# A change to a kernel

A Trainium2 kernel in raw Bass. Each change is traced through the code before it is run; then its result is given, and at the end why.

## The inputs

From the reference program:

~~~python
D_MODEL = 1024
BATCH = 1
SEQ = 512
DEPTH = 1
MEM_LEN = 256
H_MEM = 4
MEM_HD = 128
MEM_WIDTH = H_MEM * MEM_HD
Q_BLOCK = 128
H_MLA = 8
MLA_NOPE = 64
MLA_ROPE = 32
MLA_V = 64
Q_LORA = 384
KV_LORA = 256
ROPE_THETA = 10000.0
MLA_WIDTH = H_MLA * MLA_V
H_FOX = 8
FOX_HD = 64
FOX_WIDTH = H_FOX * FOX_HD
MIX_WIDTH = MLA_WIDTH + FOX_WIDTH
IN_SIZES = (Q_LORA, KV_LORA, MLA_ROPE, FOX_WIDTH, FOX_WIDTH, FOX_WIDTH, H_FOX)
IN_COLS = Q_LORA + KV_LORA + MLA_ROPE + 3 * FOX_WIDTH + H_FOX
D_FF = -(-(8 * D_MODEL) // (3 * 256)) * 256
EPS = 1e-6
kernel_name = "hymba_style_mla_fox_hybrid"
_drawn_inputs = setup_inputs
def setup_inputs(seed: int = 0) -> dict:
    key = jax.random.key(seed)
    ks = jax.random.split(key, 24)
    def dense(k, shape, fan_in):
        return jax.random.normal(k, shape, jnp.float32) * (fan_in ** -0.5)
    def gain(k, shape):
        return 1.0 + 0.02 * jax.random.normal(k, shape, jnp.float32)
    return {
        "x": jax.random.normal(ks[0], (BATCH, SEQ, D_MODEL), jnp.float32),
        "mem": jax.random.normal(ks[1], (BATCH, MEM_LEN, D_MODEL), jnp.float32),
        "mix_norm_g": gain(ks[2], (DEPTH, D_MODEL)),
        "w_in": dense(ks[3], (DEPTH, D_MODEL, IN_COLS), D_MODEL),
        "cq_norm_g": gain(ks[4], (DEPTH, Q_LORA)),
        "ckv_norm_g": gain(ks[5], (DEPTH, KV_LORA)),
        "w_uq": dense(ks[6], (DEPTH, Q_LORA, H_MLA * (MLA_NOPE + MLA_ROPE)), Q_LORA),
        "w_ukv": dense(ks[7], (DEPTH, KV_LORA, H_MLA * (MLA_NOPE + MLA_V)), KV_LORA),
        "forget_bias": jax.random.uniform(ks[8], (DEPTH, H_FOX), jnp.float32, 2.0, 6.0),
        "mla_out_g": gain(ks[9], (DEPTH, MLA_WIDTH)),
        "fox_out_g": gain(ks[10], (DEPTH, FOX_WIDTH)),
        "w_out": dense(ks[11], (DEPTH, MIX_WIDTH, D_MODEL), MIX_WIDTH),
        "mem_q_norm_g": gain(ks[12], (DEPTH, D_MODEL)),
        "mem_kv_norm_g": gain(ks[13], (DEPTH, D_MODEL)),
        "w_mq": dense(ks[14], (DEPTH, D_MODEL, MEM_WIDTH), D_MODEL),
        "w_mkv": dense(ks[15], (DEPTH, D_MODEL, 2 * MEM_WIDTH), D_MODEL),
        "w_mo": dense(ks[16], (DEPTH, MEM_WIDTH, D_MODEL), MEM_WIDTH),
        "ffn_norm_g": gain(ks[17], (DEPTH, D_MODEL)),
        "w_gate": dense(ks[18], (DEPTH, D_MODEL, D_FF), D_MODEL),
        "w_up": dense(ks[19], (DEPTH, D_MODEL, D_FF), D_MODEL),
        "w_down": dense(ks[20], (DEPTH, D_FF, D_MODEL), D_FF),
        "final_norm_g": gain(ks[21], (D_MODEL,)),
    }
def setup_inputs(seed=0):
    import zlib
    import numpy as np
    out = dict(_drawn_inputs(seed))
    spreads = {}
    factors = {'cq_norm_g': 5.555,
     'ckv_norm_g': 3.524,
     'mla_out_g': 5.284,
     'fox_out_g': 5.096,
     'mem_q_norm_g': 8.0,
     'mem_kv_norm_g': 8.0,
     'ffn_norm_g': 5.162,
     'final_norm_g': 2.74}
    for name, (base, spread) in spreads.items():
        noise = np.random.default_rng([zlib.crc32(name.encode()), seed]).standard_normal(out[name].shape)
        drawn = base * np.exp(spread * noise) if base else spread * noise
        out[name] = __import__('jax').numpy.asarray(drawn.astype(out[name].dtype))
    for name, factor in factors.items():
        out[name] = (out[name] * factor).astype(out[name].dtype)
    return out
~~~

## The kernel

This version passes the check below. Parts that the changes do not touch are left out, as marked.

~~~python
from contextlib import ExitStack
import numpy as np
import concourse.bass as bass
from concourse import mybir
F32 = mybir.dt.float32
F32R = mybir.dt.float32r
BF16 = mybir.dt.bfloat16
ALU = mybir.AluOpType
ACT = mybir.ActivationFunctionType
AX = mybir.AxisListType
P = 128
D = 1024
SEQ = 512
MEM = 256
NT = SEQ // P
NM = MEM // P
KD = D // P
NH = 8
HD = 64
ROPE = 32
QK = HD + ROPE
Q_LORA = 384
KV_LORA = 256
CQ, CKV = Q_LORA // P, KV_LORA // P
H_MEM = 4
MEM_HD = 128
D_FF = 2816
NF = D_FF // P
# ... lines 29 to 34 stand in the diff
FOX_SCALE = float(HD) ** -0.5
MEM_SCALE = float(MEM_HD) ** -0.5
MASKED = 1e30
P_OFF = [0, 128, 384, 768]
# ... lines 39 to 55 stand in the diff
        self.hi_turns = [0] * 8
        self.use = {}
    def add(self, key, bank, split=False):
        self.turns[bank] += 1
        if split:
            self.hi_turns[bank] += 1
        self.use[key] = (bank, self.turns[bank], self.hi_turns[bank])
def plan_banks():
    bk = Banks()
    for t in range(NT):
        for half in range(2):
# ... lines 67 to 77 left out
    def attention(heads):
        first, last = heads[0], heads[-1]
# ... lines 80 to 85 stand in the diff
            pt_turn[0] += 1
        def qkt(g):
            bk.add(("QT", g), 4, True)
# ... lines 89 to 95 stand in the diff
            scores(g, 3)
            scores(g, 2)
# ... lines 98 to 116 stand in the diff
    attention(list(range(NH)))
    bk.add(("cssq",), 7)
    bk.add(("ssq", 0), 6)
# ... lines 120 to 137 stand in the diff
        for half in range(2):
            bk.add(("h1T", t, half), (2 * t + half + 2) % 8, True)
# ... lines 140 to 153 left out
        for half in range(2):
# ... lines 155 to 162 left out
def build(nc, a, out):
    use = plan_banks()
    with ExitStack() as ctx:
# ... lines 166 to 178 left out
        ident = sb("ident", [P, P])
        ident_bf = sb("ident_bf", [P, P], BF16)
        mask_bf = sb("mask_bf", [P, P], BF16)
# ... lines 182 to 202 left out
        neg_max = sb("neg_max", [P, 2 * NH, NT])
        row_sum = sb("row_sum", [P, 2 * NH, NT])
        row_inv = sb("row_inv", [P, 2 * NH, NT])
        resid_flat = resid[:, :, :].rearrange("p t n -> p (t n)")
# ... lines 207 to 213 left out
        mem_row = resid_flat[:, 2560:3584]
# ... lines 215 to 222 left out
        def region(start, *dims):
            n = int(np.prod(dims))
            ap = arena[:, start:start + n]
            if len(dims) == 2:
                ap = ap.rearrange("p (a b) -> p a b", a=dims[0])
            return ap
        qt_hi, qt_lo, kt_hi, kt_lo = (region(i * 1024, 2, HALF) for i in range(4))
# ... lines 230 to 232 left out
        vf_hi, vf_lo = region(14336, NT, HALF), region(16384, NT, HALF)
# ... lines 234 to 240 stand in the diff
        mp_hi, mp_lo = region(18432, 4, HALF), region(20480, 4, HALF)
        mo_hi, mo_lo = region(14336, H_MEM, HALF), region(16384, H_MEM, HALF)
        ht_hi, ht_lo = region(0, NF, HALF), region(NF * HALF, NF, HALF)
        bank = [ctx.enter_context(nc.psum_tensor(f"bank{i}", [P, HALF], F32)) for i in range(8)]
        bank_full = [sem(f"bank_full{i}") for i in range(8)]
        bank_hi = [sem(f"bank_hi{i}") for i in range(8)]
        bank_free = [sem(f"bank_free{i}") for i in range(8)]
# ... lines 248 to 251 left out
        mem_loaded = [sem(f"mem_loaded{m}") for m in range(NM)]
# ... lines 253 to 261 left out
        xn_ready = sem("xn_ready")
# ... lines 263 to 266 left out
        max_ready = sem("max_ready")
        exp_done = sem("exp_done")
        inv_ready = sem("inv_ready")
# ... lines 270 to 276 left out
        silu_done = sem("silu_done")
        h_done = sem("h_done")
        h_hi_done = sem("h_hi_done")
        h_lo_done = sem("h_lo_done")
# ... lines 281 to 307 left out
        for stage in range(4):
# ... lines 309 to 336 left out
        for stage in range(4):
# ... lines 338 to 361 left out
        N_X, N_CQ, N_CKV, N_OUT, N_MEM, N_H1, N_H2, N_H3 = 0, 4, 8, 12, 20, 22, 26, 30
        def ssq_step(col):
            return col + 1 if col < N_CQ else col - 15
        def norm_step(col):
            if col < N_CQ:
                return col + 1
# ... lines 368 to 373 stand in the diff
        @block.sync
        def _(sp):
            def load_slab(n):
                key, pieces = slabs[n]
                slot = n % RAW
                if n >= RAW:
                    sp.wait_ge(w_lo_done, n - RAW + 1)
                for kk, width, c0, c1, src in pieces:
# ... lines 382 to 385 left out
                    sp.dma_start(dst, src).then_inc(w_loaded[slot], 16)
# ... lines 387 to 434 left out
        def _(pool):
# ... lines 436 to 453 left out
            def make_rstd(col, width, dim):
                if N_CQ <= col < N_MEM:
                    b, n, _ = use[("cssq",) if col < N_OUT else ("ssq", (col - N_OUT) // 4)]
                    pool.wait_ge(bank_free[b], n)
                else:
                    pool.wait_ge(ssq_ready, ssq_step(col))
                c = slice(col, col + width)
                link(pool.tensor_scalar(msq[:, c], ssq[:, c], 1.0 / dim, EPS, ALU.mult, ALU.add))
                pool.tensor_tensor(rstd[:, c], msq[:, c], neg_half[:, 0:width], ALU.pow).then_inc(rstd_ready, 1)
            for t in range(NT):
                make_rstd(N_X + t, 1, D)
            pool.wait_ge(xn_ready, XN_X + NT)
            for t in range(2, NT):
                b, turn, _ = use[("xT", t, 1)]
                pool.wait_ge(bank_full[b], turn)
            link(pool.memset(nat[:, :], 0.0))
# ... lines 470 to 477 stand in the diff
            def add_squares(g):
# ... lines 479 to 486 left out
            def add_latent_squares(c):
                if c in (0, CQ):
                    return
                pool.wait_ge(lat_sq_ready, c + 1)
                if c > 1:
                    pool.wait_ge(lat_sq_added, 1)
                if c > CQ:
                    pool.wait_ge(lat_sq_added, 2)
                acc = lat_acc[:, 0 if c < CQ else 1, :]
                pool.tensor_tensor(acc, acc, lat_tmp, ALU.add).then_inc(lat_sq_added, 1)
# ... lines 497 to 506 stand in the diff
                            add_latent_squares(name[1])
# ... lines 508 to 521 stand in the diff
        @block.scalar
        def _(act):
            chain = [0]
            def full(key):
                b, n, _ = use[key]
                act.wait_ge(bank_full[b], n)
                return b
            def take_hi(key, dst, rows_=slice(0, P), cols=slice(0, HALF), scale=1.0, view=None):
                b = full(key)
                src = bank[b][rows_, cols]
                if view:
                    src = view(src)
                act.activation(dst, src, ACT.Copy, scale=scale).then_inc(bank_hi[b], 1)
            def summed(key):
                b, n, _ = use[key]
                act.wait_ge(bank_free[b], n)
            def split_slab(n):
# ... lines 539 to 543 left out
                    act.wait_ge(*released[n - SPLIT])
# ... lines 545 to 554 stand in the diff
            for t in range(NT):
# ... lines 556 to 578 left out
            act.activation(fl[:, :, :], fe[:, :, :], ACT.Ln, bias=1.0).then_inc(forget_l, 1)
# ... lines 580 to 582 left out
            for t in range(NT):
                b = full(("qf", t))
                act.activation(nat_q[:, t, :, 0:HD], bank[b][:, :].rearrange("p (h c) -> p h c", h=NH), ACT.Copy,
                               scale=-FOX_SCALE).then_inc(bank_free[b], 1)
            for k in range(0, KD, 2):
                eat(("kf", k))
            for t in range(NT):
                b = full(("kf", t))
                act.activation(nat_k[:, t, :, 0:HD], bank[b][:, :].rearrange("p (h c) -> p h c", h=NH),
# ... lines 592 to 603 stand in the diff
            def attention(first, last, o_hi):
                def qk_hi(g):
                    take_hi(("QT", g), qt_hi[0:QK, g % 2, :], rows_=slice(0, QK))
                    take_hi(("KT", g), kt_hi[0:QK, g % 2, :], rows_=slice(0, QK))
                def head_out(g):
# ... lines 609 to 611 left out
                    act.wait_ge(bank_full[b], n)
# ... lines 613 to 618 left out
                    act.activation(o_hi[r, pair, :], bank[b][r, :], ACT.Copy,
# ... lines 620 to 629 stand in the diff
                            return
                        c = name[1]
                        fam = 0 if c < CQ else 1
                        if c in (2, CQ + 1):
                            act.wait_ge(lat_sq_added, 1 if c == 2 else 2)
                        act.activation(lat_acc[:, fam, :] if c in (0, CQ) else lat_tmp, bank[b][:, :],
                                       ACT.Square).then_inc(lat_sq_ready, 1)
# ... lines 637 to 660 stand in the diff
            def take_ssq(fam):
                b = full(("ssq", fam))
                act.activation(ssq[:, N_OUT + 4 * fam:N_OUT + 4 * fam + 4], bank[b][:, 0:4],
                               ACT.Copy).then_inc(bank_free[b], 1)
# ... lines 665 to 667 left out
            act.activation(ssq[:, N_CQ:N_CQ + 8], bank[b][:, 0:8], ACT.Copy).then_inc(bank_free[b], 1)
# ... lines 669 to 672 left out
            for t in range(NT):
                for n in range(2):
                    b = full(("uq", t, n))
                    act.activation(nat_q[:, t, 4 * n:4 * n + 4, 0:HD],
                                   bank[b][:, 0:384].rearrange("p (h c) -> p h c", h=4)[:, :, 0:HD], ACT.Copy,
# ... lines 678 to 687 stand in the diff
                    b = full(("ukv", t, n))
                    kv = bank[b][:, :].rearrange("p (h s c) -> p h s c", h=4, s=2)
                    kv_scale = rstd[:, N_CKV + t:N_CKV + t + 1]
                    act.activation(nat_k[:, t, 4 * n:4 * n + 4, 0:HD], kv[:, :, 0, :], ACT.Copy,
# ... lines 692 to 704 stand in the diff
                if t < NM:
                    eat(("mv", 2 * t))
# ... lines 707 to 764 left out
        def _(dve):
# ... lines 766 to 770 left out
            def take_lo(key, dst, hi, rows_=slice(0, P), cols=slice(0, HALF), scale=None, view=None):
                b, n, m = use[key]
                dve.wait_ge(bank_hi[b], m)
                src = bank[b][rows_, cols]
                if view:
                    src = view(src)
                if scale is None:
                    dve.tensor_tensor(dst, src, hi.bitcast(F32), ALU.subtract).then_inc(bank_free[b], 1)
                else:
                    dve.scalar_tensor_tensor(dst, src, scale, hi.bitcast(F32), ALU.mult,
                                             ALU.subtract).then_inc(bank_free[b], 1)
# ... lines 782 to 788 left out
            def eat(key):
                if number[key] >= 1:
                    split_slab(number[key] + 1)
# ... lines 792 to 801 stand in the diff
                if t == 1:
# ... lines 803 to 835 left out
            dve.wait_ge(bank_full[b], n)
# ... lines 837 to 839 left out
            dve.tensor_copy(nat_k[:, :, :, HD + 1], cum).then_inc(bank_free[b], 1)
            for k in range(0, KD, 2):
                eat(("kf", k))
# ... lines 843 to 854 stand in the diff
            def attention(first, last, o_hi, o_lo):
                def qk_lo(g):
                    r = slice(0, QK)
                    take_lo(("QT", g), qt_lo[r, g % 2, :], qt_hi[r, g % 2, :], rows_=r)
                    take_lo(("KT", g), kt_lo[r, g % 2, :], kt_hi[r, g % 2, :], rows_=r)
                def head_out(g):
                    r = slice(HD * (g % 2), HD * (g % 2) + HD)
                    c = (g % NH) // 2
# ... lines 863 to 872 stand in the diff
                        else:
                            take_lo(name, ct_lo[:, c, :], ct_hi[:, c, :], scale=g_lat[:, c:c + 1])
                qk_lo(first)
# ... lines 876 to 901 stand in the diff
            def norm_memory(m):
                for h in range(2):
                    s = slice(h * HALF, (h + 1) * HALF)
                    norm_rows(mem_row[:, s], mem_row[:, s], N_MEM + m, g_memkv[h]).then_inc(xn_ready, 1)
            attention(0, NH - 1, of_hi, of_lo)
            b, n, _ = use[("KT", NH - 1)]
            dve.wait_ge(bank_full[b], n)
# ... lines 909 to 913 left out
            for t in range(NT):
                for n in range(2):
                    b, _, _ = use[("uq", t, n)]
                    dve.wait_ge(nope_taken, 2 * t + n + 1)
                    if t or n:
                        before, turn, _ = use[("uq", t, 0) if n else ("uq", t - 1, 1)]
                        dve.wait_ge(bank_free[before], turn)
                    src = bank[b][:, 0:384].rearrange("p (h c) -> p h c", h=4)[:, :, HD:QK]
# ... lines 922 to 926 left out
                    dve.tensor_tensor(dst[:, :, 16:32], ra[:, :, 16:32], rb[:, :, 0:16],
# ... lines 928 to 936 stand in the diff
                    s = slice(256 * n, 256 * n + 256)
                    take_lo(("ukv", t, n), vm_lo[:, t, s].rearrange("p (h c) -> p h c", h=4),
# ... lines 939 to 952 stand in the diff
                    b, n, _ = use[("out", stage, t)]
                    if stage >= 2:
                        before, turn, _ = use[("out", stage - 2, t)]
                        dve.wait_ge(bank_free[before], turn)
                    dve.wait_ge(bank_full[b], n)
                    dve.scalar_tensor_tensor(resid[:, t, s], bank[b][:, :],
                                             rstd[:, N_OUT + 4 * fam + t:N_OUT + 4 * fam + t + 1], resid[:, t, s],
                                             ALU.mult, ALU.add).then_inc(bank_free[b], 1)
# ... lines 961 to 1046 left out
        def _(pe):
            def claim(key):
                b, n, _ = use[key]
                if n > 1:
                    pe.wait_ge(bank_free[b], n - 1)
                return b
            def ready(key):
                b, n, _ = use[key]
                pe.wait_ge(bank_free[b], n)
            def product(dst, a_hi, a_lo, b_hi, b_lo, first, last):
                pe.matmul(dst, a_hi, b_hi, start=first, stop=False, skip_group_check=True)
                pe.matmul(dst, a_hi, b_lo, start=False, stop=False, skip_group_check=True)
# ... lines 1059 to 1071 stand in the diff
                for s, key in enumerate(keys):
                    slab_ready(key)
                    for t in range(NT):
                        if s == 0 and tile_ready:
                            tile_ready(t)
                        for n in range(halves):
                            okey = out_key(t, n)
                            b = claim(okey) if s == 0 else use[okey][0]
                            for k in range(per):
                                c = chunks[s * per + k]
                                ts = slice(t * P, (t + 1) * P)
                                wh, wl = split_of(key, k, n * cols, (n + 1) * cols)
                                mm = product(bank[b][:, 0:cols], lhs_hi[:, c, ts], lhs_lo[:, c, ts], wh, wl,
                                             s == 0 and k == 0, s == len(keys) - 1 and k == per - 1)
                            last = t == NT - 1 and n == halves - 1
                            if s == len(keys) - 1:
                                mm.then_inc(bank_full[b], 1)
                            elif last:
                                mm.then_inc(w_used, 1)
                    if s == 0 and after_first:
                        after_first()
# ... lines 1093 to 1131 left out
            def attention(first, last, v_hi, v_lo):
                def qk_transposes(g):
                    h = g % NH
                    for name, src in (("QT", nat_q), ("KT", nat_k)):
                        b = claim((name, g))
# ... lines 1137 to 1153 stand in the diff
                    b = claim(("PT", g, part))
# ... lines 1155 to 1159 left out
                    mm.then_inc(bank_full[b], 1)
                def values(g):
# ... lines 1162 to 1170 left out
                    mm.then_inc(bank_full[b], 1)
                plan = fitted(first // NH)
                def fit(g, slot):
# ... lines 1174 to 1179 stand in the diff
                        if name == ("mk", 0):
# ... lines 1181 to 1186 left out
                    if quarter == 3:
                        mm.then_inc(bank_full[use[name][0]], 1)
# ... lines 1189 to 1214 stand in the diff
                                   start=True, stop=True)
                return mm
            def sum_squares(fam):
                b = claim(("ssq", fam))
                pe.wait_ge(sq_added, 3 * (fam + 1))
                sum_over_features(b, 0, sq_acc).then_inc(bank_full[b], 1)
# ... lines 1221 to 1228 left out
            pe.wait_ge(lat_sq_ready, NC_LAT)
            pe.wait_ge(lat_sq_added, NC_LAT - 2)
# ... lines 1231 to 1246 stand in the diff
                    ready(("ukv", t, n))
# ... lines 1248 to 1259 stand in the diff
                    b = claim(("mv", m)) if k == 0 else use[("mv", m)][0]
# ... lines 1261 to 1266 left out
                    if k == KD - 2:
                        mm.then_inc(bank_full[b], 1)
# ... lines 1269 to 1284 left out
            for step in MEM_STEPS:
# ... lines 1286 to 1290 left out
                elif kind == "MS":
                    ready(("mq", h))
                    ready(("mk", h))
                    for u in range(2):
                        b = claim(("MS", h, u))
                        for i in range(2):
                            q = slice((2 * u + i) * P, (2 * u + i + 1) * P)
                            mm = product(bank[b][:, i * MEM:(i + 1) * MEM], mq_hi[:, h, q], mq_lo[:, h, q],
# ... lines 1299 to 1305 stand in the diff
                            c0 = (h % 2) * D + t * MEM + j * P
                            mm = pe.transpose(bank[b][:, t * P:(t + 1) * P], work_flat[:, c0:c0 + P], ident[:, :])
                        mm.then_inc(bank_full[b], 1)
# ... lines 1309 to 1337 left out
            def claim_gate(f):
                if f >= 4:
                    pe.wait_ge(silu_done, f - 3)
                    pe.wait_ge(h_done, f - 3)
# ... lines 1342 to 1344 left out
            for half in range(2):
# ... lines 1346 to 1348 left out
                for name in ("gate", "up"):
                    mm = weights_times_tokens((name, 0), range(KD), s, xt_hi, xt_lo, where=s)
                    if half:
                        mm.then_inc(bank_full[use[(name, 0)][0]], 1)
            for f in range(1, NF):
                claim_gate(f)
                for name in ("gate", "up"):
                    slab_ready((name, f))
# ... lines 1357 to 1364 stand in the diff
                    b = use[("down", t, n)][0]
                    mm = product(bank[b][:, :], ht_hi[:, k, ts], ht_lo[:, k, ts],
# ... lines 1367 to 1375 stand in the diff
                    down(k, t)
            slab_ready(("down", NF - 2))
            pe.wait_ge(h_lo_done, NF)
# ... lines 1379 to 1392 left out
    both = [np.concatenate([m, m], axis=1) for m in (cos, sin)]
# ... lines 1394 to 1409 left out
~~~

## The check

Each version is built for the chip and then run in the instruction-level simulator with its race detector on. The run must end, and the outputs must be finite and agree with the reference within bounds. A version can fail by a data race, a semaphore race, a deadlock, NaN or inf, wrong values, a read of memory that it has not written, or a refusal by the build. The simulator fills memory that was never written with NaN and refuses most reads of bytes that still belong to an earlier tile.

## Change 1, to the kernel above

~~~diff
--- before.py
+++ after.py
@@ -29,6 +29,7 @@
 HALF = 512
 EPS = 1e-6
 SLOT = 1024
+TILE_ORDER = (3, 2, 0, 1)
 RAW = 3
 SPLIT = 2
 MLA_SCALE = float(QK) ** -0.5
@@ -39,17 +40,26 @@
 P_COLS = 1280
 NC_LAT = CQ + CKV
 RF = ROPE + NH
+MEMT_SLOT = (0, 5)
+MEM_SQUARE_SLOT = 3
 SLOTS = 3
 def fitted(fam):
-    names = [("cT", c) for c in range(NC_LAT)] if fam == 0 else [("mk", h) for h in range(H_MEM)]
-    first, room = (0, 8 * SLOTS) if fam == 0 else (SLOTS, 7 * SLOTS)
-    n = 4 * len(names)
-    return {first + q * room // n: (names[q // 4], q % 4) for q in range(n)}
+    plan = {}
+    names, first = [("cT", c) for c in range(NC_LAT - 1)], 0
+    if fam == 1:
+        names, first = [("mk", h) for h in range(H_MEM)], 8 * SLOTS - 4 * H_MEM
+        for m in range(NM):
+            for half in range(2):
+                plan[MEMT_SLOT[m] + half] = (("memT", m, half), 3)
+    room, n = 8 * SLOTS - first, 4 * len(names)
+    plan.update({first + q * room // n: (names[q // 4], q % 4) for q in range(n)})
+    return plan
 C_CQ, C_CKV, C_ROPE, C_QF, C_KF, C_VF, C_F = 0, 384, 640, 672, 1184, 1696, 2208
 MEM_STEPS = ([("mq", 0), ("mq", 1), ("MS", 0), ("mq", 2), ("MPT", 0), ("MS", 1), ("mq", 3), ("MPV", 0), ("MPT", 1),
               ("MS", 2), ("MPV", 1), ("mo", 0, 0, 0), ("mo", 0, 0, 1), ("MPT", 2), ("MS", 3), ("MPV", 2),
               ("mo", 0, 0, 2), ("mo", 0, 0, 3), ("MPT", 3), ("MPV", 3)]
              + [("mo", 0, 2, t) for t in range(NT)] + [("mo", 1, k, t) for t in range(NT) for k in (0, 2)])
+OUT_BANKS = [(4, 5, 7, 0), (1, 2, 3, 6)] * 2
 class Banks:
     def __init__(self):
         self.turns = [0] * 8
@@ -80,6 +90,8 @@
         plan = fitted(first // NH)
         def scores(g, i):
             bk.add(("S", g, i), s_turn[0] % 2)
+            if i == 2:
+                bk.use[("S", g, 0)] = bk.use[("S", g, 2)]
             s_turn[0] += 1
         def transposed(g, part):
             bk.add(("PT", g, part), 2 + pt_turn[0] % 2, True)
@@ -89,7 +101,7 @@
             bk.add(("KT", g), 5, True)
         def fit(g, slot):
             name, quarter = plan.get((g - first) * SLOTS + slot, (None, 0))
-            if name and quarter == 0:
+            if name and (quarter == 0 or name[0] == "memT"):
                 bk.add(name, 7, True)
         qkt(first)
         for g in heads:
@@ -98,19 +110,22 @@
             fit(g, 0)
             if g > first + 1:
                 bk.add(("PV", g - 2), 6, True)
+            if g < last:
+                qkt(g + 1)
             if g > first:
                 transposed(g - 1, 0)
             scores(g, 1)
-            if g < last:
-                qkt(g + 1)
             fit(g, 1)
             if g > first:
                 transposed(g - 1, 1)
-            scores(g, 0)
-            if g > first:
                 transposed(g - 1, 2)
             fit(g, 2)
         bk.add(("PV", last - 1), 6, True)
+        if first == 0:
+            bk.add(("cT", NC_LAT - 1), 7, True)
+        else:
+            for t in range(NT):
+                bk.add(("out", 0, t), OUT_BANKS[0][t])
         for part in range(3):
             transposed(last, part)
         bk.add(("PV", last), 6, True)
@@ -120,18 +135,14 @@
     for t in range(NT):
         for n in range(2):
             bk.add(("uq", t, n), 2 * t + n)
-    for half in range(2):
-        bk.add(("memT", 0, half), half, True)
     for t in range(NT):
         for n in range(2):
             bk.add(("ukv", t, n), 2 * t + n, True)
-    for half in range(2):
-        bk.add(("memT", 1, half), half, True)
     attention(list(range(NH, 2 * NH)))
     bk.add(("ssq", 1), 7)
-    for stage in range(4):
+    for stage in range(1, 4):
         for t in range(NT):
-            bk.add(("out", stage, t), 4 * (stage % 2) + t)
+            bk.add(("out", stage, t), OUT_BANKS[stage][t])
     for m in range(NM):
         bk.add(("mv", m), m, True)
     for t in range(NT):
@@ -234,7 +245,7 @@
         of_hi, of_lo = region(18432, NT, HALF), region(20480, NT, HALF)
         om_hi, om_lo = vf_hi, vf_lo
         mt_hi, mt_lo = (x[:, 4:8, :].rearrange("p a (b n) -> p (a b) n", b=2) for x in (xt_hi, xt_lo))
-        mem_junk = region(6656, 1, D)[:, 0, :]
+        mem_junk = [region(start, 1, D)[:, 0, :] for start in (6656, 12288)]
         mk_hi, mk_lo = region(9216, H_MEM, MEM), region(10240, H_MEM, MEM)
         mv_hi, mv_lo = region(11264, NM, HALF), region(12288, NM, HALF)
         mq_hi, mq_lo = region(0, H_MEM, HALF), region(2048, H_MEM, HALF)
@@ -368,6 +379,8 @@
             steps = {N_CQ: 5, N_CKV: 6, N_OUT: 7, N_MEM: 8, N_MEM + 1: 9, N_OUT + 4: 10}
             return steps[col] if col in steps else col - 11
         XN_X, XN_MEM, XN_H1, XN_H2, XN_H3 = 0, 4, 8, 12, 16
+        def score_col(i):
+            return 3 * P if i == 0 else 0
         def squares_added(g):
             return 3 * (g // NH) + (g % NH) // 2
         block = ctx.enter_context(nc.Block())
@@ -470,8 +483,7 @@
             pool.memset(nat_q[:, :, :, HD + 1:HD + 2], 1.0).then_inc(nat_cleared, 1)
             pool.memset(nat_k[:, :, :, HD:HD + 1], 1.0).then_inc(nat_cleared, 1)
             def normalise(g, i):
-                n = 4 * g + (3 - i)
-                pool.wait_ge(inv_ready, n + 1)
+                pool.wait_ge(inv_ready, 3 * g + {3: 1, 2: 2, 0: 2, 1: 3}[i])
                 s = (g % 2) * P_COLS + P_OFF[i]
                 p = resid_flat[:, s:s + P * (i + 1)]
                 pool.tensor_scalar(p, p, row_inv[:, g, i:i + 1], None, ALU.mult).then_inc(probs_ready, 1)
@@ -497,10 +509,12 @@
             for fam in range(2):
                 plan = fitted(fam)
                 for g in range(fam * NH, (fam + 1) * NH):
-                    for i in (3, 2, 1, 0):
+                    for i in TILE_ORDER:
                         normalise(g, i)
                     if g > fam * NH + 1:
                         add_squares(g - 2)
+                    if fam == 1 and g == NH + (MEM_SQUARE_SLOT - 1) // SLOTS:
+                        make_rstd(N_MEM + 1, 1, D)
                     for slot in range(SLOTS):
                         name, quarter = plan.get((g % NH) * SLOTS + slot, (None, 0))
                         if fam == 0 and name and quarter == 3:
@@ -508,14 +522,14 @@
                 add_squares((fam + 1) * NH - 2)
                 add_squares((fam + 1) * NH - 1)
                 if fam == 0:
+                    add_latent_squares(NC_LAT - 1)
                     make_rstd(N_CQ, 4, Q_LORA)
                     pool.wait_ge(rstd_ready, norm_step(N_CQ))
                     link(pool.tensor_scalar(q_scale[:, :], rstd[:, N_CQ:N_CQ + 4], -MLA_SCALE, None, ALU.mult))
                     make_rstd(N_CKV, 4, KV_LORA)
                 make_rstd(N_OUT + 4 * fam, 4, HALF)
                 if fam == 0:
-                    for m in range(NM):
-                        make_rstd(N_MEM + m, 1, D)
+                    make_rstd(N_MEM, 1, D)
             for base in (N_H1, N_H2, N_H3):
                 for t in range(NT):
                     make_rstd(base + t, 1, D)
@@ -545,10 +559,12 @@
                 act.activation(w_hi[:, n % SPLIT, 0:cols], w_raw[:, n % RAW, 0:cols], ACT.Copy).then_inc(w_hi_done, 1)
             def square_rows(src, junk, col):
                 act.activation(junk, src, ACT.Square, accum_out=ssq[:, col:col + 1]).then_inc(ssq_ready, 1)
+            def take_transposed_half(name, t, half, hi):
+                take_hi((name, t, half), hi[:, 4 * half:4 * half + 4, t * P:(t + 1) * P],
+                        view=lambda s: s.rearrange("p (c n) -> p c n", c=4))
             def take_transposed(name, t, hi):
                 for half in range(2):
-                    take_hi((name, t, half), hi[:, 4 * half:4 * half + 4, t * P:(t + 1) * P],
-                            view=lambda s: s.rearrange("p (c n) -> p c n", c=4))
+                    take_transposed_half(name, t, half, hi)
             def eat(key):
                 if number[key] >= 1:
                     split_slab(number[key] + 1)
@@ -592,12 +608,13 @@
                                ACT.Copy).then_inc(bank_free[b], 1)
             def exp_scores(g, i):
                 b, n, _ = use[("S", g, i)]
-                act.wait_ge(max_ready, 4 * g + (3 - i) + 1)
+                act.wait_ge(max_ready, 4 * g + TILE_ORDER.index(i) + 1)
                 s = (g % 2) * P_COLS + P_OFF[i]
-                w = P * (i + 1)
-                act.activation(resid_flat[:, s:s + w], bank[b][:, 0:w], ACT.Exp, scale=-1.0,
-                               bias=neg_max[:, g, i:i + 1],
-                               accum_out=row_sum[:, g, i:i + 1]).then_inc(bank_free[b], 1)
+                w, c = P * (i + 1), score_col(i)
+                ins = act.activation(resid_flat[:, s:s + w], bank[b][:, c:c + w], ACT.Exp, scale=-1.0,
+                                     bias=neg_max[:, g, i:i + 1], accum_out=row_sum[:, g, i:i + 1])
+                if i != 2:
+                    ins.then_inc(bank_free[b], 1)
             def pt_hi_half(g, part):
                 lo, hi = ((0, 512), (512, 1024), (1024, 1280))[part]
                 take_hi(("PT", g, part), pt_hi[:, g % 2, lo:hi], cols=slice(0, hi - lo))
@@ -620,10 +637,19 @@
                                    scale=g_out[r, g // 2:g // 2 + 1]).then_inc(bank_hi[b], 1)
                 plan = fitted(first // NH)
                 def fit(g, slot):
-                    name, quarter = plan.get((g - first) * SLOTS + slot, (None, 0))
-                    if name and quarter == 0:
+                    n = (g - first) * SLOTS + slot
+                    name, quarter = plan.get(n, (None, 0))
+                    if name and name[0] == "memT":
+                        take_transposed_half(*name, mt_hi)
+                    elif name:
+                        fit_product(name, quarter)
+                    if first and n == MEM_SQUARE_SLOT:
+                        act.wait_ge(mem_loaded[1], 16)
+                        square_rows(mem_row, mem_junk[1], N_MEM + 1)
+                def fit_product(name, quarter):
+                    if quarter == 0:
                         eat(name)
-                    if name and quarter == 3:
+                    if quarter == 3:
                         b = full(name)
                         if name[0] == "mk":
                             take_hi(name, mk_hi[:, name[1], :], cols=slice(0, MEM))
@@ -637,24 +663,28 @@
                         take_hi(name, ct_hi[:, c, :], scale=g_lat[:, c:c + 1])
                 qk_hi(first)
                 for g in range(first, last + 1):
-                    exp_scores(g, 3)
-                    exp_scores(g, 2)
+                    for i in (3, 2, 0):
+                        exp_scores(g, i)
                     fit(g, 0)
                     if g > first + 1:
                         head_out(g - 2)
+                    if g < last:
+                        qk_hi(g + 1)
                     if g > first:
                         pt_hi_half(g - 1, 0)
                     exp_scores(g, 1)
-                    if g < last:
-                        qk_hi(g + 1)
                     fit(g, 1)
                     if g > first:
                         pt_hi_half(g - 1, 1)
-                    exp_scores(g, 0)
-                    if g > first:
                         pt_hi_half(g - 1, 2)
                     fit(g, 2)
                 head_out(last - 1)
+                if first == 0:
+                    for quarter in (0, 3):
+                        fit_product(("cT", NC_LAT - 1), quarter)
+                else:
+                    for k in (4, 6):
+                        eat(("out", 0, k))
                 for part in range(3):
                     pt_hi_half(last, part)
                 head_out(last)
@@ -678,10 +708,8 @@
                                    scale=q_scale[:, t:t + 1]).then_inc(nope_taken, 1)
                     if t == 1 and n == 1:
                         act.wait_ge(mem_loaded[0], 48)
-                        square_rows(mem_row, mem_junk, N_MEM)
-            eat(("ukv", 0))
-            take_transposed("memT", 0, mt_hi)
-            for k in range(1, CKV):
+                        square_rows(mem_row, mem_junk[0], N_MEM)
+            for k in range(CKV):
                 eat(("ukv", k))
             for t in range(NT):
                 for n in range(2):
@@ -692,13 +720,9 @@
                                    scale=kv_scale).then_inc(act_chain, 1)
                     act.activation(vm_hi[:, t, 256 * n:256 * n + 256].rearrange("p (h c) -> p h c", h=4),
                                    kv[:, :, 1, :], ACT.Copy, scale=kv_scale).then_inc(bank_hi[b], 1)
-                    if t == 1 and n == 1:
-                        act.wait_ge(mem_loaded[1], 16)
-                        square_rows(mem_row, mem_junk, N_MEM + 1)
-            take_transposed("memT", 1, mt_hi)
             attention(NH, 2 * NH - 1, om_hi)
             take_ssq(1)
-            for stage in range(4):
+            for stage in range(1, 4):
                 for k in (4, 6) if stage < 2 else (0, 2):
                     eat(("out", stage, k))
             for t in range(NT):
@@ -792,10 +816,12 @@
             def norm_rows(dst, src, col, gain):
                 dve.wait_ge(rstd_ready, norm_step(col))
                 return dve.scalar_tensor_tensor(dst, src, rstd[:, col:col + 1], gain, ALU.mult, ALU.mult)
+            def take_transposed_half(name, t, half, hi, lo):
+                s = (slice(None), slice(4 * half, 4 * half + 4), slice(t * P, (t + 1) * P))
+                take_lo((name, t, half), lo[s], hi[s], view=lambda x: x.rearrange("p (c n) -> p c n", c=4))
             def take_transposed(name, t, hi, lo):
                 for half in range(2):
-                    s = (slice(None), slice(4 * half, 4 * half + 4), slice(t * P, (t + 1) * P))
-                    take_lo((name, t, half), lo[s], hi[s], view=lambda x: x.rearrange("p (c n) -> p c n", c=4))
+                    take_transposed_half(name, t, half, hi, lo)
             dve.wait_ge(g_mix_loaded, 16)
             for t in range(NT):
                 norm_rows(x_rows[t], resid[:, t, :], N_X + t, g_mix).then_inc(xn_ready, 1)
@@ -843,12 +869,14 @@
             def negated_max(g, i):
                 b, n, _ = use[("S", g, i)]
                 dve.wait_ge(bank_full[b], n)
-                dve.tensor_reduce(neg_max[:, g, i:i + 1], bank[b][:, 0:P * (i + 1)], AX.X,
+                c = score_col(i)
+                dve.tensor_reduce(neg_max[:, g, i:i + 1], bank[b][:, c:c + P * (i + 1)], AX.X,
                                   ALU.min).then_inc(max_ready, 1)
             def invert(g, i):
                 b, n, _ = use[("S", g, i)]
                 dve.wait_ge(bank_free[b], n)
-                dve.reciprocal(row_inv[:, g, i:i + 1], row_sum[:, g, i:i + 1]).then_inc(inv_ready, 1)
+                c = slice(0, 3, 2) if i == 2 else slice(i, i + 1)
+                dve.reciprocal(row_inv[:, g, c], row_sum[:, g, c]).then_inc(inv_ready, 1)
             def pt_lo_half(g, part):
                 lo, hi = ((0, 512), (512, 1024), (1024, 1280))[part]
                 take_lo(("PT", g, part), pt_lo[:, g % 2, lo:hi], pt_hi[:, g % 2, lo:hi], cols=slice(0, hi - lo))
@@ -863,10 +891,18 @@
                     take_lo(("PV", g), o_lo[r, c, :], o_hi[r, c, :], rows_=r, scale=g_out[r, g // 2:g // 2 + 1])
                 plan = fitted(first // NH)
                 def fit(g, slot):
-                    name, quarter = plan.get((g - first) * SLOTS + slot, (None, 0))
-                    if name and quarter == 0:
+                    n = (g - first) * SLOTS + slot
+                    name, quarter = plan.get(n, (None, 0))
+                    if name and name[0] == "memT":
+                        take_transposed_half(*name, mt_hi, mt_lo)
+                    elif name:
+                        fit_product(name, quarter)
+                    if first and n == MEM_SQUARE_SLOT + 1:
+                        norm_memory(1)
+                def fit_product(name, quarter):
+                    if quarter == 0:
                         eat(name)
-                    if name and quarter == 3:
+                    if quarter == 3:
                         c = name[1]
                         if name[0] == "mk":
                             take_lo(name, mk_lo[:, c, :], mk_hi[:, c, :], cols=slice(0, MEM))
@@ -876,26 +912,30 @@
                 for g in range(first, last + 1):
                     negated_max(g, 3)
                     negated_max(g, 2)
+                    negated_max(g, 0)
                     invert(g, 3)
+                    invert(g, 2)
                     fit(g, 0)
                     if g > first + 1:
                         head_out(g - 2)
-                    invert(g, 2)
+                    if g < last:
+                        qk_lo(g + 1)
+                    negated_max(g, 1)
                     if g > first:
                         pt_lo_half(g - 1, 0)
-                    negated_max(g, 1)
-                    if g < last:
-                        qk_lo(g + 1)
                     invert(g, 1)
                     fit(g, 1)
                     if g > first:
                         pt_lo_half(g - 1, 1)
-                    negated_max(g, 0)
-                    if g > first:
                         pt_lo_half(g - 1, 2)
-                    invert(g, 0)
                     fit(g, 2)
                 head_out(last - 1)
+                if first == 0:
+                    for quarter in (0, 3):
+                        fit_product(("cT", NC_LAT - 1), quarter)
+                else:
+                    for k in (4, 6):
+                        eat(("out", 0, k))
                 for part in range(3):
                     pt_lo_half(last, part)
                 head_out(last)
@@ -928,9 +968,7 @@
                                       ALU.add).then_inc(bank_free[b], 1)
                     if t == 1 and n == 1:
                         norm_memory(0)
-            eat(("ukv", 0))
-            take_transposed("memT", 0, mt_hi, mt_lo)
-            for k in range(1, CKV):
+            for k in range(CKV):
                 eat(("ukv", k))
             for t in range(NT):
                 for n in range(2):
@@ -939,14 +977,12 @@
                             vm_hi[:, t, s].rearrange("p (h c) -> p h c", h=4),
                             scale=rstd[:, N_CKV + t:N_CKV + t + 1],
                             view=lambda x: x.rearrange("p (h s c) -> p h s c", h=4, s=2)[:, :, 1, :])
-                    if t == 1 and n == 1:
-                        norm_memory(1)
-            take_transposed("memT", 1, mt_hi, mt_lo)
             attention(NH, 2 * NH - 1, om_hi, om_lo)
             dve.wait_ge(x_again, 16)
             for stage in range(4):
-                for k in (4, 6) if stage < 2 else (0, 2):
-                    eat(("out", stage, k))
+                if stage:
+                    for k in (4, 6) if stage < 2 else (0, 2):
+                        eat(("out", stage, k))
                 fam, s = stage // 2, slice(HALF * (stage % 2), HALF * (stage % 2) + HALF)
                 dve.wait_ge(rstd_ready, norm_step(N_OUT + 4 * fam))
                 for t in range(NT):
@@ -1059,13 +1095,15 @@
                 return pe.matmul(dst, a_lo, b_hi, start=False, stop=last, skip_group_check=True)
             def slab_ready(key):
                 pe.wait_ge(w_lo_done, number[key] + 1)
+            def transpose_half(name, t, half, src):
+                b = claim((name, t, half))
+                for c in range(4):
+                    mm = pe.transpose(bank[b][:, c * P:(c + 1) * P],
+                                      src[:, (4 * half + c) * P:(4 * half + c + 1) * P], ident[:, :])
+                mm.then_inc(bank_full[b], 1)
             def transpose_rows(name, t, src):
                 for half in range(2):
-                    b = claim((name, t, half))
-                    for c in range(4):
-                        mm = pe.transpose(bank[b][:, c * P:(c + 1) * P],
-                                          src[:, (4 * half + c) * P:(4 * half + c + 1) * P], ident[:, :])
-                    mm.then_inc(bank_full[b], 1)
+                    transpose_half(name, t, half, src)
             def tokens_times_weights(keys, out_key, lhs_hi, lhs_lo, cols, chunks, halves=1, tile_ready=None,
                                      after_first=None):
                 per = slabs[number[keys[0]]][1][0][0]
@@ -1137,17 +1175,20 @@
                         for t in range(NT):
                             mm = pe.transpose(bank[b][0:QK, t * P:(t + 1) * P], src[:, t, h, :], ident[:, :])
                         mm.then_inc(bank_full[b], 1)
-                def scores(g, i):
-                    b = claim(("S", g, i))
-                    if i == 3:
+                def scores(g, *tiles):
+                    b = claim(("S", g, tiles[0]))
+                    if tiles[0] == 3:
                         ready(("QT", g))
                         ready(("KT", g))
-                    w = P * (i + 1)
-                    q, k = slice(i * P, w), slice(0, w)
-                    product(bank[b][:, 0:w], qt_hi[0:QK, g % 2, q], qt_lo[0:QK, g % 2, q], kt_hi[0:QK, g % 2, k],
-                            kt_lo[0:QK, g % 2, k], True, False)
-                    pe.matmul(bank[b][:, i * P:w], ident_bf[:, :], mask_bf[:, :], start=False, stop=True,
-                              skip_group_check=True).then_inc(bank_full[b], 1)
+                    for i in tiles:
+                        w = P * (i + 1)
+                        q, k = slice(i * P, w), slice(0, w)
+                        c = score_col(i)
+                        product(bank[b][:, c:c + w], qt_hi[0:QK, g % 2, q], qt_lo[0:QK, g % 2, q],
+                                kt_hi[0:QK, g % 2, k], kt_lo[0:QK, g % 2, k], True, False)
+                        mm = pe.matmul(bank[b][:, c + i * P:c + w], ident_bf[:, :], mask_bf[:, :], start=False,
+                                       stop=True, skip_group_check=True)
+                    mm.then_inc(bank_full[b], 1)
                 def probs_transposes(g, part):
                     if part == 0:
                         pe.wait_ge(probs_ready, 4 * (g + 1))
@@ -1174,6 +1215,13 @@
                     name, quarter = plan.get((g - first) * SLOTS + slot, (None, 0))
                     if not name:
                         return
+                    if name[0] == "memT":
+                        if name[2] == 0:
+                            pe.wait_ge(xn_ready, XN_MEM + 2 * (name[1] + 1))
+                        transpose_half(*name, mem_row)
+                        return
+                    fit_product(name, quarter)
+                def fit_product(name, quarter):
                     if quarter == 0:
                         slab_ready(name)
                         claim(name)
@@ -1189,26 +1237,34 @@
                 qk_transposes(first)
                 for g in range(first, last + 1):
                     scores(g, 3)
-                    scores(g, 2)
+                    scores(g, 2, 0)
                     fit(g, 0)
                     if g > first + 1:
                         values(g - 2)
+                    if g < last:
+                        qk_transposes(g + 1)
                     if g > first:
                         probs_transposes(g - 1, 0)
                     scores(g, 1)
-                    if g < last:
-                        qk_transposes(g + 1)
                     fit(g, 1)
                     if g > first:
                         probs_transposes(g - 1, 1)
-                    scores(g, 0)
-                    if g > first:
                         probs_transposes(g - 1, 2)
                     fit(g, 2)
                 values(last - 1)
+                if first == 0:
+                    for quarter in range(4):
+                        fit_product(("cT", NC_LAT - 1), quarter)
+                else:
+                    out_projection(0)
                 for part in range(3):
                     probs_transposes(last, part)
                 values(last)
+            def out_projection(stage):
+                fam = stage // 2
+                tokens_times_weights([("out", stage, k) for k in ((4, 6) if stage < 2 else (0, 2))],
+                                     lambda t, n: ("out", stage, t), *((of_hi, of_lo), (om_hi, om_lo))[fam],
+                                     HALF, [0, 1, 2, 3])
             def sum_over_features(b, col, squares):
                 for t in range(NT):
                     mm = pe.matmul(bank[b][:, col + t:col + t + 1], squares[:, t * P:(t + 1) * P], ones[:, 0:1],
@@ -1231,16 +1287,13 @@
             sum_over_features(b, 0, lat_acc[:, 0, :])
             sum_over_features(b, 4, lat_acc[:, 1, :]).then_inc(bank_full[b], 1)
             sum_squares(0)
+            ready(("PV", NH - 1))
             for c in range(NC_LAT):
                 ready(("cT", c))
             tokens_times_weights([("uq", k) for k in range(CQ)], lambda t, n: ("uq", t, n), ct_hi, ct_lo, 384,
                                  [0, 1, 2], 2)
-            pe.wait_ge(xn_ready, XN_MEM + 2)
-            transpose_rows("memT", 0, mem_row)
             tokens_times_weights([("ukv", k) for k in range(CKV)], lambda t, n: ("ukv", t, n), ct_hi, ct_lo, 512,
                                  [3, 4], 2)
-            pe.wait_ge(xn_ready, XN_MEM + 4)
-            transpose_rows("memT", 1, mem_row)
             for t in range(NT):
                 for n in range(2):
                     ready(("uq", t, n))
@@ -1248,12 +1301,10 @@
             pe.wait_ge(krope_nat, 2)
             attention(NH, 2 * NH - 1, vm_hi, vm_lo)
             sum_squares(1)
-            for stage in range(4):
-                fam = stage // 2
-                oh, ol = ((of_hi, of_lo), (om_hi, om_lo))[fam]
-                ready(("PV", NH * (fam + 1) - 1))
-                tokens_times_weights([("out", stage, k) for k in ((4, 6) if stage < 2 else (0, 2))],
-                                     lambda t, n: ("out", stage, t), oh, ol, HALF, [0, 1, 2, 3])
+            for stage in range(1, 4):
+                if stage == 2:
+                    ready(("PV", 2 * NH - 1))
+                out_projection(stage)
             for k in range(0, KD, 2):
                 slab_ready(("mv", k))
                 for m in range(NM):
@@ -1299,7 +1350,7 @@
                                          mk_hi[:, h, :], mk_lo[:, h, :], True, True)
                         mm.then_inc(bank_full[b], 1)
                 elif kind == "MPT":
-                    pe.wait_ge(inv_ready, 64 + 4 * (h + 1))
+                    pe.wait_ge(inv_ready, 3 * 2 * NH + 4 * (h + 1))
                     for j in range(NM):
                         b = claim(("MPT", h, j))
                         for t in range(NT):
@@ -1357,8 +1408,6 @@
                     if f < 4:
                         claim((name, f))
                     with_all_tokens((name, f))
-            pe.wait_ge(silu_done, NF)
-            pe.wait_ge(h_done, NF)
             def down(k, t):
                 ts = slice(t * P, (t + 1) * P)
                 for n in range(2):
@@ -1367,9 +1416,14 @@
                                  *split_of(("down", k), 0, n * HALF, (n + 1) * HALF), k == 0, k == NF - 1)
                     if k == NF - 1:
                         mm.then_inc(bank_full[b], 1)
-                    elif t == NT - 1 and n == 1:
+                    elif t == (1 if k == 0 else NT - 1) and n == 1:
                         mm.then_inc(w_used, 1)
-            for k in range(NF - 2):
+            slab_ready(("down", 0))
+            pe.wait_ge(h_lo_done, 1)
+            for t in (2, 3, 0, 1):
+                claim_gate({2: NF, 3: NF + 1, 0: NF + 2, 1: NF + 3}[t])
+                down(0, t)
+            for k in range(1, NF - 2):
                 slab_ready(("down", k))
                 pe.wait_ge(h_lo_done, k + 1)
                 for t in range(NT):
~~~

### Trace

1. The hunks, in order.
- Constants: `TILE_ORDER = (3, 2, 0, 1)`, `MEMT_SLOT`, `MEM_SQUARE_SLOT`, `OUT_BANKS`. `fitted` drops cT 4 from family 0 and adds memT to family 1.
- Bank plan: S0 shares the bank and turn of S2. The QT/KT order moves, cT 4 moves behind `("PV", last - 1)`, out stage 0 moves inside attention, and memT moves to bank 7.
- `mem_junk` becomes two arena regions, and `score_col` is new.
- Pool: new `inv_ready` targets, moved `make_rstd(N_MEM + 1)`, late `add_latent_squares(4)`.
- ACT and DVE: new head order, paired reciprocal, memT and the memory square inside `fit`, out stage 0 slabs eaten inside attention.
- PE: matching order, `out_projection`, MPT target, reordered first down step.

2. Score bank turns. Each head now adds three S turns: S3, S2 and S1. For g=0 these are banks 0, 1, 0; for g=1 they are 1, 0, 1; the last head, g=15, is odd as well. S2 fills columns 0..383. S0 starts at `3 * P` = 384 and fills 384..511, so the bank holds exactly 512 fp32. S0's `start=True` clears the bits of the whole bank, but S2's mask matmul has already been issued and matmuls complete in order. The Trainium skill's PSUM page says bits are cleared, not data, so S2's values survive.

3. Freeing that bank. `if i != 2: ins.then_inc(bank_free[b], 1)` gives one increment per turn, from exp 0, which follows exp 2 on the strictly FIFO ACT queue. S1's claim waits for exp 3, the previous turn in its bank. The counts match.

4. Max and inverse counts. DVE issues max in order 3, 2, 0, 1, and ACT waits `4 * g + TILE_ORDER.index(i) + 1`; for g=5 these are 21, 22, 23, 24. Inversions number three per head. `slice(0, 3, 2)` covers columns 0 and 2 after exp 0 has freed the bank. Pool waits 3g+1, 3g+2, 3g+2, 3g+3. Sixteen heads give 48, and MPT now waits `3 * 2 * NH + 4 * (h + 1)` = 52 for h=0, where the old base was 64.

5. Do two engines touch the shared S2/S0 bank at once? max 2 raises `max_ready`, after which exp 2 may read columns 0..383 while max 0 reads 384..511. No printed wait separates them. The Trainium skill's PSUM page counts even two reads of one bank × quadrant as a collision on silicon. exp 3 (512 columns) precedes exp 2 on ACT while DVE does max 2 (384) and max 0 (128), so overlap is possible. Both accesses are reads, of disjoint bytes, with the same values in any order. Whether the check's detector reports read against read is not settled by the printed lines. This stays open as the main risk.

6. Head order for deadlock, middle trip g=5. PE runs S3, S2+S0, values 3, QT/KT 6, PT(4,0), S1, PT(4,1), PT(4,2). ACT and DVE follow the same sequence. DVE does max 1 before `pt_lo_half(g - 1, 0)`, and S1 needs only PT(4,0) issued, not emptied. PT(4,2) reuses PT(4,0)'s bank after S1, when DVE can free it. PT(4,0) needs `probs_ready` 20, from head 4's inverses in the preceding trip. No cycle appears.

7. Earlier `qk_hi(g + 1)`: it writes slot (g+1)%2, last read by scores(g-1,1). That matmul precedes the QT(g+1) transposes on PE, and `full` waits for those. Probability slot g%2 is rewritten after scores(g,3), which PE issues after PT(g-2,2). Both reuses close.

8. cT 4 in family 0: the plan slots are 0, 1, 3, ..., 22, all distinct. ACT waits `lat_sq_added` 2 for c=4. Pool raised it to 1 for c=1 and 2 for c=2 (quarter 3 at slot 16), then waits `lat_sq_ready` 5. PE waits 5 and `NC_LAT - 2` = 3. add_squares(7) precedes that on Pool but needs only head 7's output, which does not depend on it.

9. memT in family 1: slots 0, 1, 5, 6, with mk at 8..23. Each memT half is its own bank 7 turn, planned in the same order. PE waits `xn_ready` 6 and 8, and `norm_memory` adds two per row. The square of row 1 is at slot 3 (g=9), and Pool's wait for `ssq_ready` 6 comes after `normalise(8, ·)`. ACT reaches the square without head 9's normalisation, and PT(8) already has its 36. rstd steps stay in order: 7, 8, 9, 10.

10. `mem_junk[1]` covers 12288..13311, the range of `mv_lo`, whose product follows attention. The owner of those bytes before attention is on left-out lines. The storage of `g_memkv` and the load of row 1 are also left out. They must outlast the later uses, but no printed line shows a conflict.

11. out stage 0: banks 4, 5, 7, 0 are claimed after QT, KT, mk 3 and S are freed. `of_hi` and `of_lo` are protected by the added `ready(("PV", NH - 1))`. `sum_squares(1)` claims bank 7 and waits for DVE to empty out(0,2). That needs `x_again`, and DVE does not wait for ssq 1 at stage 0, since its rstd step is 7. `eat(("out", 0, 6))` splits the next slab, after PE has used (out,0,4). The sync engine's order between `x_again` and that slab is left out.

12. down 0: the order t = 2, 3, 0, 1 pairs with `claim_gate(22..25)`, so `silu_done` and `h_done` reach 19, 20, 21, 22. Those are gates 18..21, whose remainders mod 4 are 2, 3, 0, 1. `w_used` fires at t=1, the last trip for k=0. By k=1 both removed waits have been met in full.

13. Weighing. Values, counts and queue order agree wherever lines are printed. The riskiest new access is exp 2's read beside max 0 in the shared bank, and no printed line closes it; it is read against read, changes no simulated value, and would be fatal only if the detector reports such pairs. The left-out sync loads are a smaller risk of deadlock. A pass is somewhat more likely than not, with a PSUM bank conflict as the leading alternative.

Verdict before the run: it passes the check (chance of passing: 57 in 100).

### Result

The version failed with a data race.

~~~text
PsumBankConflict: PSUM bank conflict (core 0): Activation READ(bank1) and the earlier DVE READ(bank1) both use PSUM bank 1, partitions 0-31, and nothing orders them: the earlier instruction is DVE instruction #46 and engine Activation is only synchronized with DVE instructions through #45.
Prior Instruction I-1730 : DVE TensorReduce wait:S[bank_full1]>=4 out=[dt.float32@neg_max_set:[[64, 128], [1, 1]]] in=[dt.float32@bank1_set+384:[[512, 128], [1, 128]]] op=AluOpType.min axis=AxisListType.X  update:S[max_ready]++1
Current Instruction I-689 : ACT Activation wait:S[max_ready]>=2 out=[dt.float32@resid_set+384:[[4096, 128], [1, 384]], dt.float32@row_sum_set+2:[[64, 128], [1, 1]]] in=[dt.float32@bank1_set:[[512, 128], [1, 384]], dt.float32@neg_max_set+2:[[64, 128], [1, 1]], -1, 0] func=ActivationFunctionType.Exp 
~~~

## Trying a fix

Step 5 found this. In bank 1, head 0's max 0 is the TensorReduce at `+384`, DVE #46; exp 2 reads 384 columns from the bank's start after `max_ready` 2, only DVE #45. Exp 2 must wait for count 3, which max 0 raises.

~~~diff
--- before.py
+++ after.py
@@ -609,5 +609,5 @@
             def exp_scores(g, i):
                 b, n, _ = use[("S", g, i)]
-                act.wait_ge(max_ready, 4 * g + TILE_ORDER.index(i) + 1)
+                act.wait_ge(max_ready, 4 * g + {3: 1, 2: 3, 0: 3, 1: 4}[i])
                 s = (g % 2) * P_COLS + P_OFF[i]
                 w, c = P * (i + 1), score_col(i)
~~~

Exp 2 now starts after both reductions in its bank, and exp 0 follows on the same engine. DVE issues max 0 directly after max 2, and PE fills both tiles before one `bank_full` increment, so the longer wait adds no cycle. No count changes. The remaining risk is a second fault that this early stop hid, likely in the left-out sync loads for memory row 1 or `x_again`; a pass is more likely. Chance of passing: 80 in 100.

The patched version passed the check.

The run confirms that waiting for `4 * g + 3` orders exp 2 after max 0; the bank conflict is gone, and the second fault that the forecast feared did not show. This cures the fault and keeps the shared bank. Only the overlap of exp 2 with max 0 is given up, which was the fault itself; tiles 3, 0 and 1 keep their old wait values. The patched version was not run on a chip.

## Why change 1 failed

The deciding rule is the Trainium skill's PSUM page's: ScalarE and VectorE reads of one bank and quadrant at the same time collide, disjoint columns included, raise `PSUM_COLLISION` and mostly return wrong data. A chip would meet this fault wherever the two reads overlap; this was not run on one. Before the change each score tile had its own bank turn, so waiting for its own maximum covered DVE's only read of that turn.

The trace in hindsight. Step 5 found the very pair, "exp 2 may read columns 0..383 while max 0 reads 384..511", and said that no printed wait separates them. It left the matter open because it was unsure that the detector reports read against read, and step 13 weighed that doubt into a pass.

The doubt rested on "the same values in any order". That treats the pair as an ordinary memory race, where reads commute, and it is false for a chip on which the two reads overlap. The PSUM page that the step cited speaks of the bank and quadrant and not of the bytes, so it gave reason to expect a failure. The check's text does not name PSUM bank conflicts; the result reports this one as a data race.

The deciding counts, in steps 2 and 4, hold. No fault from the left-out loads that steps 10 and 11 doubted showed in the patched version's run.

To carry over. When a change packs two tiles into one PSUM bank, check that any two accesses to one bank and quadrant by different engines are ordered, one way or the other, reads of different columns included. A wait for a tile's own producer need not order the accesses to the other tile.
